# A change to a kernel

A Trainium2 kernel in Tile. Each change is traced through the code before it is run; then its result is given, and at the end why.

## The inputs

From the reference program:

~~~python
D_MODEL = 1024
BATCH = 1
SEQ = 2048
DEPTH = 1
MLSTM_HEADS = 4
MLSTM_HEAD_DIM = 128
MLSTM_WIDTH = MLSTM_HEADS * MLSTM_HEAD_DIM
MLSTM_CHUNK = 128
N_GATES = 4 * MLSTM_HEADS
MLA_HEADS = 4
QK_NOPE = 128
QK_ROPE = 64
V_HEAD = 128
Q_LORA = 256
KV_LORA = 128
MLA_WIDTH = MLA_HEADS * V_HEAD
Q_BLOCK = 128
ROPE_THETA = 10000.0
D_MIX = MLSTM_WIDTH + MLA_WIDTH
OFF_Q = 0
OFF_K = OFF_Q + MLSTM_WIDTH
OFF_V = OFF_K + MLSTM_WIDTH
OFF_O = OFF_V + MLSTM_WIDTH
OFF_G = OFF_O + MLSTM_WIDTH
OFF_CQ = OFF_G + N_GATES
OFF_CKV = OFF_CQ + Q_LORA
OFF_KR = OFF_CKV + KV_LORA
IN_COLS = OFF_KR + QK_ROPE
D_FF = 2816
CONV_WIDTH = 3
PLE_DIM = 256
EPS = 1e-6
kernel_name = 'hybrid_mlstm_mla_convffn_block'
_drawn_inputs = setup_inputs
def setup_inputs(seed: int = 0) -> dict:
    key = jax.random.key(seed)
    ks = jax.random.split(key, 24)
    f32 = jnp.float32
    def nrm(k, shape, scale):
        return jax.random.normal(k, shape, f32) * scale
    def gain(k, shape):
        return 1.0 + 0.02 * jax.random.normal(k, shape, f32)
    gate_i = nrm(ks[4], (DEPTH, 2, MLSTM_HEADS), 0.1)
    gate_f = jnp.linspace(3.0, 6.0, MLSTM_HEADS, dtype=f32) + nrm(ks[5], (DEPTH, 2, MLSTM_HEADS), 0.1)
    b_gates = jnp.stack([gate_i, gate_f], axis=2).reshape(DEPTH, N_GATES)
    return {
        'x': nrm(ks[0], (BATCH, SEQ, D_MODEL), 1.0),
        'p': nrm(ks[1], (DEPTH, BATCH, SEQ, PLE_DIM), 1.0),
        'ln_mix_g': gain(ks[2], (DEPTH, D_MODEL)),
        'w_in': nrm(ks[3], (DEPTH, D_MODEL, IN_COLS), D_MODEL ** -0.5),
        'b_gates': b_gates,
        'conv_qk_w': nrm(ks[6], (DEPTH, CONV_WIDTH, 2 * MLSTM_WIDTH), CONV_WIDTH ** -0.5),
        'conv_qk_b': nrm(ks[7], (DEPTH, 2 * MLSTM_WIDTH), 0.02),
        'mlstm_norm_g': gain(ks[8], (DEPTH, MLSTM_WIDTH)),
        'q_norm_g': gain(ks[9], (DEPTH, Q_LORA)),
        'w_uq': nrm(ks[10], (DEPTH, Q_LORA, MLA_HEADS * (QK_NOPE + QK_ROPE)), Q_LORA ** -0.5),
        'kv_norm_g': gain(ks[11], (DEPTH, KV_LORA)),
        'w_ukv': nrm(ks[12], (DEPTH, KV_LORA, MLA_HEADS * (QK_NOPE + V_HEAD)), KV_LORA ** -0.5),
        'w_out': nrm(ks[13], (DEPTH, D_MIX, D_MODEL), D_MIX ** -0.5),
        'ln_ffn_g': gain(ks[14], (DEPTH, D_MODEL)),
        'w_up': nrm(ks[15], (DEPTH, D_MODEL, 2 * D_FF), D_MODEL ** -0.5),
        'conv_ffn_w': nrm(ks[16], (DEPTH, CONV_WIDTH, 2 * D_FF), CONV_WIDTH ** -0.5),
        'conv_ffn_b': nrm(ks[17], (DEPTH, 2 * D_FF), 0.02),
        'w_down': nrm(ks[18], (DEPTH, D_FF, D_MODEL), D_FF ** -0.5),
        'ple_norm_g': gain(ks[19], (DEPTH, D_MODEL)),
        'w_ple_gate': nrm(ks[20], (DEPTH, D_MODEL, D_MODEL), D_MODEL ** -0.5),
        'w_ple_proj': nrm(ks[21], (DEPTH, PLE_DIM, D_MODEL), PLE_DIM ** -0.5),
        'ple_post_g': gain(ks[22], (DEPTH, D_MODEL)),
        'final_g': gain(ks[23], (D_MODEL,)),
    }
def setup_inputs(seed=0):
    import zlib
    import numpy as np
    out = dict(_drawn_inputs(seed))
    spreads = {}
    factors = {'ln_mix_g': 4.211,
     'conv_qk_b': 64.0,
     'mlstm_norm_g': 31.963,
     'q_norm_g': 8.0,
     'kv_norm_g': 8.0,
     'ln_ffn_g': 4.344,
     'conv_ffn_b': 4.432,
     'ple_norm_g': 64.0,
     'ple_post_g': 56.512,
     'final_g': 8.462}
    for name, (base, spread) in spreads.items():
        noise = np.random.default_rng([zlib.crc32(name.encode()), seed]).standard_normal(out[name].shape)
        drawn = base * np.exp(spread * noise) if base else spread * noise
        out[name] = __import__('jax').numpy.asarray(drawn.astype(out[name].dtype))
    for name, factor in factors.items():
        out[name] = (out[name] * factor).astype(out[name].dtype)
    return out
~~~

## The kernel

This version passes the check below. Parts that the changes do not touch are left out, as marked.

~~~python
# ... lines 1 to 4 stand in the diff
from concourse import mybir
from concourse.masks import make_identity
from concourse._compat import with_exitstack
F32 = mybir.dt.float32
F32R = mybir.dt.float32r
BF16 = mybir.dt.bfloat16
AF = mybir.ActivationFunctionType
ALU = mybir.AluOpType
# ... lines 13 to 15 left out
P = 128
S = 2048
D = 1024
KT = D // P
NT = S // P
NH = 4
W_IN_COLS = 2512
OFF_K = 512
OFF_V = 1024
OFF_O = 1536
OFF_R = 2048
NREST = W_IN_COLS - OFF_R
# ... lines 28 to 31 left out
SB = 512
# ... lines 33 to 36 left out
def pause(n):
    for _ in range(n):
        yield
def _f(ap):
    return ap.bitcast(F32)
def _rot(kind, idx):
    idx = list(idx)
    i = 0
    while True:
        yield f"{kind}{idx[i % len(idx)]}"
        i += 1
class Block:
    def __init__(self, ctx, tc, d):
        self.ctx, self.tc, self.nc, self.d = ctx, tc, tc.nc, d
        nc = self.nc
        self.px = ctx.enter_context(tc.tile_pool(name="px", bufs=1))
        self.pw = ctx.enter_context(tc.tile_pool(name="pw", bufs=1))
        self.cst = ctx.enter_context(tc.tile_pool(name="cst", bufs=1))
        self.sm1 = ctx.enter_context(tc.tile_pool(name="sm1", bufs=1))
        self.smp = ctx.enter_context(tc.tile_pool(name="smp", bufs=12))
        self.place = ctx.enter_context(tc.tile_pool(name="place", bufs=1))
        self.dram = ctx.enter_context(tc.tile_pool(name="dram", bufs=1, space=DRAM))
        self.ident = self.cst.tile([P, P], F32, name="ident")
        make_identity(nc, self.ident)
        self.nhalf = self.cst.tile([P, 8], F32, name="nhalf")
        nc.vector.memset(self.nhalf, -0.5)
        self.gt = self.cst.tile([P, 16, 16], F32, name="gt")
        dt = self.dram.tile
        self.qk_d = dt([NT, P, 8, P], F32, name="qk_d")
        self.v_d = dt([NT, P, 512], F32, name="v_d")
        self.o_d = dt([NT, P, 512], F32, name="o_d")
# ... lines 68 to 73 stand in the diff
        self.row_d = dt([P, 2, P], F32, name="row_d")
        self.r_d = dt([S], F32, name="r_d")
        self.y_d = dt([NT, P, 8, P], F32, name="y_d")
        self.h1_d = dt([NT, P, D], F32, name="h1_d")
        self.x2_d = dt([P, KT, S], F32, name="x2_d")
        self.t_d = dt([2, 4, P, 4, 512], F32, name="t_d")
# ... lines 80 to 82 left out
    def at(self, tag, shape, dt=F32, name=None):
        pool = {"x": self.px, "w": self.pw}.get(tag[0], self.place)
        return pool.tile(shape, dt, name=name or f"pl_{tag}", tag=tag)
# ... lines 86 to 88 left out
    def split(self, src, hi, lo, act=True, sub=None):
        nc = self.nc
        if act:
            nc.scalar.copy(hi, src)
        else:
            nc.vector.tensor_copy(hi, src)
        (sub or nc.vector).tensor_tensor(lo, src, _f(hi), op=ALU.subtract)
    def split_g(self, src, g, hi, lo):
        nc = self.nc
        nc.scalar.activation(hi, src, AF.Copy, scale=g)
        nc.vector.scalar_tensor_tensor(lo, src, g, _f(hi), op0=ALU.mult, op1=ALU.subtract)
    def mm3(self, out, lh, ll, rh, rl, first, last, more=False):
        mm = lambda *a, **k: self.nc.tensor.matmul(*a, **k, skip_group_check=more)
        mm(out, ll, rh, start=first, stop=False)
        mm(out, lh, rl, start=False, stop=False)
        mm(out, lh, rh, start=False, stop=last)
# ... lines 105 to 111 left out
    def row_bcast(self, tile_, ap, n):
        self.nc.sync.dma_start(tile_, ap.unsqueeze(0).broadcast_to([P, n]))
        return tile_
    def run(self, out):
        def pools(es, side, *names):
            for n, b in names:
                setattr(self, "p" + n, es.enter_context(self.tc.tile_pool(
                    name=n, bufs=b, space=PSUM, side=side, reuse_waits="tile")))
# ... lines 120 to 137 left out
    def bank(self, shape=None, name="bk"):
        return self.psc.tile(shape or [P, 512], F32, name=name, tag="sc")
    def tbank(self, shape=None, name="tb"):
        return self.ptr.tile(shape or [P, 4, P], F32, name=name, tag="tr")
    def in_proj(self):
        nc, d = self.nc, self.d
        xh = [[self.at(f"x{4 * c + 2 * f}", [P, 4, 512], F32R, f"xh{c}{f}") for f in range(2)] for c in range(4)]
        xl = [[self.at(f"x{4 * c + 2 * f + 1}", [P, 4, 512], F32R, f"xl{c}{f}") for f in range(2)] for c in range(4)]
        wrot, rrot, trot, srot = _rot("w", range(9)), _rot("w", range(9, 13)), _rot("t", range(4)), _rot("s", range(3))
        w_in = d["w_in"][0].rearrange("(a b p) c -> a p b c", b=2, p=P)
        def load_w(c0, n, before=None):
            out, raws = [], []
            def load(k2):
                raw = self.at(next(rrot), [P, 2, 512], name="wraw")
                nc.sync.dma_start(raw[:, :, :n], w_in[k2, :, :, c0:c0 + n])
                raws.append(raw)
            if before:
                for k2 in range(3):
                    load(k2)
                before()
            for k2 in range(KT // 2):
                if k2 == len(raws):
                    load(k2)
                raw = raws[k2]
                for b in range(2):
                    w = self.at(next(wrot), [P, 2, 512], F32R, "wsp")
                    self.split_g(raw[:, b, :n], gcol[:, 2 * k2 + b:2 * k2 + b + 1], w[:, 0, :n], w[:, 1, :n])
                    out.append(w)
            return out
# ... lines 167 to 194 left out
        def rest(st):
            ps = nat(st, ws, NREST)
            rx = rcol[:, st:st + 1]
            for i, o in ((0, st), (8, NT - 1 - st)):
                nc.vector.scalar_tensor_tensor(self.gt[:, i:i + 8, o], ps[:, i:i + 8], rx, bg[:, i:i + 8],
# ... lines 200 to 202 left out
            sc = self.at(next(srot), [P, 6, 32], name="sc6")
# ... lines 204 to 222 left out
            return nn
        def turn_rest(st, nn):
# ... lines 225 to 231 stand in the diff
        nc.sync.dma_start(gcol, d["g_turned"])
        rcol = self.cst.tile([P, NT], F32, name="rcol")
# ... lines 234 to 241 left out
        ws = load_w(OFF_R, NREST, lambda: split_x(0, xq[0]))
        ssq_x(0, xq.pop(0))
        for st in range(NT + LAG_X):
            if st + 1 < NT:
                xq[st + 1] = load_x(st + 1)
            if st == 0:
                gn = self.at("t5", [P, 384], name="gn")
                self.row_bcast(gn[:, 0:256], d["q_norm_g"][0], 256)
                self.row_bcast(gn[:, 256:384], d["kv_norm_g"][0], 128)
                bg = self.row_bcast(self.cst.tile([P, 16], F32, name="bg"), d["b_gates"][0], 16)
# ... lines 252 to 258 left out
        ws = load_w(OFF_V, 512)
        for st in range(NT):
            ps = nat(st, ws, 512)
            if st < LAG_R:
                turn_rest(NT - LAG_R + st, nq.pop(NT - LAG_R + st))
            t = self.at(next(trot), [P, 512], name="vo")
            nc.vector.tensor_scalar(t, ps, rcol[:, st:st + 1], None, op0=ALU.mult)
            nc.sync.dma_start(self.v_d[st], t)
        ws = load_w(OFF_O, 512)
        go = self.row_bcast(self.at("t6", [P, 512], name="go"), d["mlstm_norm_g"][0], 512)
        for st in range(NT):
            ps = nat(st, ws, 512)
            t = self.at(next(trot), [P, 512], name="vo")
# ... lines 272 to 274 left out
        cw = self.at("w13", [32, P], name="cw")
        nc.sync.dma_start(cw[0:24], d["conv_qk_w"][0].rearrange("t (j p) -> (t j) p", p=P))
        nc.sync.dma_start(cw[24:32], d["conv_qk_b"][0].rearrange("(j p) -> j p", p=P))
        pc = self.tbank([P, 32])
        nc.tensor.transpose(pc, cw, self.ident[:32, :32])
# ... lines 280 to 286 stand in the diff
            nc.sync.dma_start(raw, d["w_in"][0, :, j * P:(j + 1) * P].rearrange("(k p) c -> p k c", p=P))
            out = []
            for f in range(2):
                w = self.at(next(wrot), [P, 4, 2, P], F32R, "wqk")
                for k in range(4):
                    kt = 4 * f + k
                    self.split_g(raw[:, kt], gcol[:, kt:kt + 1], w[:, k, 0], w[:, k, 1])
# ... lines 294 to 308 stand in the diff
                                               op0=ALU.mult, op1=ALU.add)
# ... lines 310 to 360 stand in the diff
        pool, tag = ((self.ptr, "tr"), (self.ppv, "pv"), (self.ptr, "tr"), (self.pml, "ml"))[self.ng % 4]
        return pool.tile(shape or [P, 512], F32, name=name, tag=tag)
    def load_kr(self):
        raws = []
        for c in range(2):
            raws.append(self.at(("w5", "w7")[c], [P, 1024], name="krr"))
            self.nc.sync.dma_start(raws[c], self.rest_d[:, 3, c * 1024:(c + 1) * 1024])
        return raws
    def split_kr(self, raws):
        self.kr2, self.krl = [self.at(f"x{14 + i}", [P, S], F32R, f"kr{i}") for i in range(2)]
        for c in range(4):
            sl = slice(c * 512, (c + 1) * 512)
            self.split(raws[c // 2][:, (c % 2) * 512:(c % 2) * 512 + 512], self.kr2[:, sl], self.krl[:, sl])
    def load_kv(self, i, place):
        raw = self.at(place, [P, 1024], name="kvr")
        hs = slice((i % 2) * 1024, (i % 2) * 1024 + 1024)
        self.nc.sync.dma_start(raw, self.vv_d.rearrange("p k c -> p (k c)")[:, hs] if i // 2 else self.rest_d[:, 2, hs])
        return raw
    def split_kv(self, raws, quarters):
        for i in quarters:
            a = i // 2
            if i % 2 == 0:
                t = [self.at(f"x{12 - 2 * a + b}", [P, S], F32R, f"kv{a}{b}") for b in range(2)]
                if a:
                    self.vh, self.vl = t
                else:
                    self.kh, self.kl = t
# ... lines 388 to 395 stand in the diff
        uq = self.at("w3", [P, NH, 256], name="uqt")
        nc.sync.dma_start(uq, d["w_uq_turned"])
        uk, uv = [self.at(("t4", "t5")[i], [P, NH, P], name="ukvt") for i in range(2)]
        for i, t in enumerate((uk, uv)):
            nc.sync.dma_start(t, d["w_ukv_turned"][:, i])
        self.wqr = []
        for kt in range(2):
            r = self.at(("w13", "w4")[kt], [P, 768], name="wqr")
            nc.sync.dma_start(r, d["w_uq"][0, kt * P:(kt + 1) * P, :])
            self.wqr.append(r)
        def load(h):
            r = self.at("w8", [P, D], name="wor")
            nc.sync.dma_start(r, d["w_out"][0, 512 + h * P:512 + (h + 1) * P, :])
            return r
        raw = load(0)
        yield from pause(3)
        for kt in range(2):
            ps = self.gbank([P, NH, P])
            for h in range(NH):
                mm(ps[:, h], uq[:, h, kt * P:(kt + 1) * P], uk[:, h], start=True, stop=True)
            nc.scalar.copy(self.wqr[kt].rearrange("p (h c) -> p h c", h=NH)[:, :, 0:P], ps)
            yield
        for h in range(NH):
            wh, wl = [self.at(t, [P, D], F32R, "woa") for t in ("w5", "w7")]
            self.split(raw, wh, wl)
            if h + 1 < NH:
                raw = load(h + 1)
            us = self.at(f"s{h % 2}", [P, 2, P], F32R, "uvs")
            self.split(uv[:, h], us[:, 0], us[:, 1])
# ... lines 425 to 433 left out
    def q_up(self):
        nc, d = self.nc, self.d
        wq = []
        for kt in range(2):
# ... lines 438 to 445 left out
        raw = load(0)
        for _ in range(3):
            yield
        for c in range(8):
            sl = slice(c * 256, (c + 1) * 256)
# ... lines 451 to 461 left out
            for t in range(2):
# ... lines 463 to 482 left out
                for i in range(2):
                    h = 2 * t + i
                    ws = slice(h * 192, h * 192 + P)
# ... lines 486 to 498 left out
    def gates(self):
        nc = self.nc
        gt = self.gt.rearrange("p (r f h) c -> p r f h c", r=2, f=2)
# ... lines 502 to 505 left out
        slots = iter([m[:, i] for m in mem for i in range(m.shape[1])])
# ... lines 507 to 532 left out
        pt = pbank()
# ... lines 534 to 556 left out
        pt = self.pml.tile([P, 2, 16], F32, name="gps", tag="ml")
        nc.tensor.matmul(pt, sel, mg, start=True, stop=True)
# ... lines 559 to 566 left out
        pt = self.pml.tile([P, 16], F32, name="gps", tag="ml")
# ... lines 568 to 571 left out
        pt = pbank()
# ... lines 573 to 597 left out
        pt = pbank()
        nc.tensor.transpose(pt, sb, self.ident)
        V.tensor_copy(cols["s"], pt)
    def mlstm(self):
        nc = self.nc
        mm = nc.tensor.matmul
        hc = lambda n, r, j: self.cols[n].rearrange("p (r c h) -> p r c h", r=2, h=NH)[:, r, j]
        mbank = lambda s: self.pml.tile(s, F32, name="mb", tag="ml")
        def load_v(c):
            v1 = self.at(f"t{c % 2}", [P, NH, 129], name="v1")
            nc.sync.dma_start(v1[:, :, 0:P], self.v_d[c].rearrange("p (h e) -> p h e", h=NH))
            nc.vector.memset(v1[:, :, P:129], 1.0)
            return v1
        def turn_k(kn, kT):
            pk = mbank([P, NH, P])
            for h in range(NH):
                nc.tensor.transpose(pk[:, h, :], kT[:, h, :], self.ident)
            nc.scalar.copy(kn, pk)
        def state(r, j, kk, v1, old, new):
            kn, kw = kk[:, 0], kk[:, 1]
            nc.vector.scalar_tensor_tensor(kw, kn, KSCALE, hc("w", r, j).unsqueeze(2).broadcast_to([P, NH, P]),
                                           op0=ALU.mult, op1=ALU.mult)
            yield from pause(3)
            for hp in range(2):
                ps = mbank([P, 2, 256])
                for i in range(2):
                    h = hp * 2 + i
                    mm(ps[:, i, 0:129], kw[:, h, :], v1[:, h, :], start=True, stop=True)
# ... lines 626 to 629 left out
                                                   op0=ALU.mult, op1=ALU.add)
                yield from pause(2)
# ... lines 632 to 641 stand in the diff
            yield
            new = self.at(f"t{4 + (c - 1) % 2}", [P, NH, 129], name="cb")
            yield from state(1, NT - 1 - c, kk, v1, cb, new)
# ... lines 645 to 648 left out
        for c in range(NT):
            qk = self.at(f"w{5 + c % 2}", [P, 8, P], name="qk")
            nc.sync.dma_start(qk, self.qk_d[c])
            v1 = load_v(c)
# ... lines 653 to 655 left out
            for r in range(2):
# ... lines 657 to 659 left out
                nc.sync.dma_start(rw.rearrange("p h a t -> p (h a t)"), rsrc.unsqueeze(0).broadcast_to([P, D]))
                rows.append(rw)
            og = self.at("t6", [P, 512], name="og")
            nc.sync.dma_start(og, self.o_d[c])
            if c < NT - 1:
                kk = self.at("w12", [P, 2, NH, P], name="kk")
# ... lines 666 to 669 left out
            mk2 = self.at("w9", [P, 2, NH, P], name="mk")
# ... lines 671 to 692 left out
            for r in range(2):
                j = c if r == 0 else NT - 1 - c
                for hp in range(2):
# ... lines 696 to 712 left out
                    yield from pause(3)
            if c < NT - 1:
                cn = self.at(f"t{2 + (c + 1) % 2}", [P, NH, 129], name="cf")
                yield from state(0, c, kk, v1, cf, cn)
# ... lines 717 to 724 left out
            yield from pause(4)
            pt = mbank([P, NH, P])
            for h in range(NH):
                nc.tensor.transpose(pt[:, h, :], hh[:, h, :], self.ident)
# ... lines 729 to 740 stand in the diff
            qv[h, pr] = q
        def split_q(h, pr):
            q = qv[h, pr]
            self.split(_f(q[:, 2]), q[:, 0], q[:, 1])
        class Tile:
            pass
        def score_bank(s, kb):
            h, qt = s.h, s.qt
            q = qv[h, qt // 2]
            o = (qt % 2) * P
            ks = slice(kb * 512, (kb + 1) * 512)
            ps = self.bank()
            mm(ps, q[:, 1, o:o + P], kh[:, ks], start=True, stop=False)
            mm(ps, q[:, 3, o:o + P], self.krl[:, ks], start=False, stop=False)
            mm(ps, q[:, 0, o:o + P], kl[:, ks], start=False, stop=False)
            mm(ps, q[:, 3, o:o + P], self.kr2[:, ks], start=False, stop=False)
            mm(ps, q[:, 0, o:o + P], kh[:, ks], start=False, stop=True)
            nc.vector.tensor_reduce(s.mx[:, kb:kb + 1], ps, axis=AX.X, op=ALU.max)
            s.banks.append(ps)
        def start(h, qt):
            s = Tile()
            s.h, s.qt, s.banks, s.p = h, qt, [], []
            s.mx = self.stat(4, "mx")
            return s
        def soft(s):
            s.nm = self.stat(1, "nm")
            nc.vector.tensor_reduce(s.nm, s.mx, axis=AX.X, op=ALU.max)
            nc.vector.tensor_scalar(s.nm, s.nm, -ASCALE, None, op0=ALU.mult)
            s.rs = self.stat(4, "rs")
        def expo(s, kb):
            if kb % 2 == 0:
                s.pe = self.at(next(prot), [P, 2, 512], name="pe")
            nc.scalar.activation(s.pe[:, kb % 2], s.banks[kb], AF.Exp, bias=s.nm, scale=ASCALE,
# ... lines 774 to 782 stand in the diff
                pts.append(self.at(next(ptrot), [P, 2, 4, 256], F32R, "pt"))
            t = self.tbank()
            for j in range(4):
                nc.tensor.transpose(t[:, j, :], s.p[kb][:, j * P:(j + 1) * P], self.ident)
            self.split(t, pts[kb][:, 0, :, o:o + P], pts[kb][:, 1, :, o:o + P])
        def pv(w, half):
            h, pr, pts = w.h, w.pr, w.pts
            if half == 0:
                w.ps = self.ppv.tile([P, 256], F32, name="ppv", tag="pv")
            vh, vl = self.vh, self.vl
            for kb in (2 * half, 2 * half + 1):
                for j in range(4):
                    kt = kb * 4 + j
                    ks = slice(kt * P, (kt + 1) * P)
# ... lines 797 to 814 stand in the diff
            due[0] += rate
            if due[0] >= 1:
# ... lines 817 to 835 stand in the diff
                load_q(seq[i + 3][0], seq[i + 3][1] // 2)
            nxt = start(*seq[i + 1]) if i + 1 < len(seq) else None
            if qt % 2 == 0 and i + 2 < len(seq):
                split_q(seq[i + 2][0], seq[i + 2][1] // 2)
            if nxt is None:
                self.ps0 = self.pml.tile([P, 512], F32, name="wo0", tag="ml")
                self.out_mm(self.ps0, self.y0, range(4), slice(0, 512))
            for op in order:
                if op == ".":
                    pump()
                elif op[0] == "s" and nxt:
                    score_bank(nxt, int(op[1]))
                elif op[0] == "t":
                    transp(cur, int(op[1]), pts)
                elif op == "X" and nxt:
# ... lines 851 to 857 stand in the diff
                    pend.h, pend.pr, pend.pts = h, qt // 2, pts
                    pv(pend, 0)
                elif op == "V" and pend is not None:
                    pv(pend, 1)
            if qt % 2:
# ... lines 863 to 868 stand in the diff
        nc = self.nc
        ssq = self.stat(1, "nt_s")
# ... lines 871 to 873 left out
    def transpose_out(self, xn, otag, dst, two=True):
        nc = self.nc
        if two:
            pt = self.two([P, KT, P], "nt_p")
            pt = (pt[:, 0:4], pt[:, 4:8])
        else:
            pt = (self.tbank(), self.tbank())
        xo = self.at(otag, [P, KT, P], name="nt_o")
        for f in range(2):
            for j in range(4):
                kt = f * 4 + j
                nc.tensor.transpose(pt[f][:, j, :], xn[:, kt * P:(kt + 1) * P], self.ident)
            nc.scalar.copy(xo[:, f * 4:f * 4 + 4], pt[f])
        nc.sync.dma_start(dst, xo)
    def load_wo(self, k):
        nc = self.nc
        raw = self.at("w13" if k < 4 else ("w13", "w12")[k % 2], [P, D], name="wor")
        nc.sync.dma_start(raw, self.d["w_out"][0, k * P:(k + 1) * P, :] if k < 4 else self.wo_d[k - 4])
        w = self.at(f"x{k}", [P, 2, D], F32R, f"wo{k}")
        self.split(raw, w[:, 0], w[:, 1])
        self.wo.append(w)
# ... lines 895 to 900 stand in the diff
            return y[:, :, 0:4], y[:, :, 4:8]
        ys = []
        for f in range(2):
            ys.append(self.at(("w4", "w9")[f], [P, 2, 4, P], F32R, "yhl"))
            self.split(yr[:, 4 * f:4 * f + 4], ys[f][:, 0], ys[f][:, 1])
        return ys
    def out_mm(self, ps, y, ks, fs):
        for k in ks:
            w = self.wo[k]
            yk = y[k // 4][:, :, k % 4]
            self.mm3(ps, yk[:, 0], yk[:, 1], w[:, 0, fs], w[:, 1, fs], k == 0, k == KT - 1)
    def out_proj(self):
# ... lines 913 to 917 left out
        for k in range(4, KT):
            self.load_wo(k)
# ... lines 920 to 927 stand in the diff
            if c == 5:
                self.load_taps()
            if c == 8:
# ... lines 931 to 940 stand in the diff
                self.up_prep(0)
                self.up_load(1)
            for hf in range(2):
                fs = slice(hf * 512, (hf + 1) * 512)
                begun = c == 0 and hf == 0
                ps = self.ps0 if begun else self.bank()
                self.out_mm(ps, y, range(4 if begun else 0, KT), fs)
# ... lines 948 to 953 left out
            y, xt = nxt
# ... lines 955 to 963 left out
    def ffn_taps(self):
# ... lines 965 to 968 left out
        for a, cw in enumerate(self.cw):
            pc = self.tbank([P, nct])
            nc.tensor.transpose(pc, cw, self.ident[:nct, :nct])
            nc.vector.tensor_copy(self.taps[:, a, :], pc)
    OPX = {"B11": (8, 9), "T1": (12, 13), "T2": (14, 15), "B21": (0, 1), "T3": (2, 3), "T4": (4, 5), "B22": (6, 7)}
    PAIRS = (("w3", "w4"), ("x10",), ("w5", "w6"), ("x11",), ("w8", "w9"))
# ... lines 975 to 980 stand in the diff
                kt, o = k + i // 2 * 4, t0 + i % 2 * SB
                r.append(self.at(f"t{i}", [P, SB], name="tsum"))
# ... lines 983 to 1004 stand in the diff
                o = b * 2 * SB + (int(n[2]) - 1) * SB
                src = self.x2_d[:, (int(n[1]) - 1) * 4 + k, o:o + SB]
            self.nc.sync.dma_start(raw, src)
            self.split(raw, hi[:, k], lo[:, k])
            yield
    def up_load(self, i):
        nc = self.nc
        b, c = divmod(i, NC2)
        w = lambda half, k0, k1: self.d["w_up"][0, k0 * P:k1 * P, (half * NC2 + c) * P:(half * NC2 + c + 1) * P].rearrange(
            "(k p) c -> p k c", p=P)
        tags = ("w12", "w13", "w0", "w1")
        self.raw = getattr(self, "raw", {})
        if b == 0:
            g, v = [self.at(t, [P, KT, P], name="fwr") for t in tags[i % 2 * 2:i % 2 * 2 + 2]]
            nc.sync.dma_start(g, w(0, 0, KT))
            nc.sync.dma_start(v, w(1, 0, KT))
            self.raw[i] = g, v
            return
        g = self.at(tags[0], [P, KT, P], name="fwr")
        nc.sync.dma_start(g, w(0, 0, KT))
        v = self.at(tags[1], [P, 4, P], name="fwr")
        nc.sync.dma_start(v, w(1, 4, KT))
# ... lines 1027 to 1029 left out
        self.raw[i] = g, v, sv, sg
    def up_pair(self, src):
        self.npair = getattr(self, "npair", -1) + 1
        tags = self.PAIRS[self.npair % 5]
        if len(tags) == 1:
            t = self.at(tags[0], [P, 2, D], F32R, "fw2")
            hi, lo = t[:, 0], t[:, 1]
        else:
            hi, lo = [self.at(t, [P, D], F32R, "fw1") for t in tags]
        self.split(src, hi, lo)
        return [(hi[:, o:o + SB], lo[:, o:o + SB]) for o in (0, SB)]
    def up_prep(self, i):
# ... lines 1042 to 1044 left out
        raw = self.raw.pop(i)
# ... lines 1046 to 1054 left out
        else:
            sv, sg = flat(raw[1]), g
            lo, hi = slice(0, SB), slice(SB, D)
# ... lines 1058 to 1070 left out
    def up(self):
# ... lines 1072 to 1074 left out
        T = slice(0, SB), slice(SB, 2 * SB)
        class Pair:
            pass
        def prod(out, w, x, more=False):
            wh, wl = w
            xh, xl = self.xop[x]
# ... lines 1081 to 1091 left out
        def conv(s):
            b, c = divmod(s.i, NC2)
            ts = []
            for half, u in enumerate((s.ug, s.uv)):
                ct = half * NC2 + c
                if b:
                    nc.vector.tensor_copy(u[:, 0:2], edge[:, ct])
                else:
                    nc.vector.memset(u[:, 0:2], 0.0)
                t = self.at(("w7", "w11")[half], [P, 2 * SB], name="fgv")
                nc.scalar.activation(t, u[:, 0:2 * SB], AF.Identity, bias=taps[:, 3, ct:ct + 1], scale=taps[:, 0, ct:ct + 1])
                for tap in (1, 2):
                    nc.vector.scalar_tensor_tensor(t, u[:, tap:tap + 2 * SB], taps[:, tap, ct:ct + 1], t,
                                                   op0=ALU.mult, op1=ALU.add)
                nc.scalar.copy(edge[:, ct], u[:, 2 * SB:2 * SB + 2])
                if half == 0:
                    nc.scalar.activation(t, t, AF.Silu)
                ts.append(t)
            tt(ts[1], ts[1], ts[0], op=ALU.mult)
            if b:
                nc.sync.dma_start(self.hid_d[c, :, 2 * SB - 1:4 * SB - 1], ts[1])
            else:
                nc.sync.dma_start(self.hid_d[c, :, 0:2 * SB - 1], ts[1][:, 1:])
        def turn(s, f):
# ... lines 1116 to 1119 left out
            for j in range(4):
                kt = f * 4 + j
# ... lines 1122 to 1126 left out
        sums = self.sums(1)
        for i in range(n):
            b, c = divmod(i, NC2)
            first, last = i == 0, i == NC2 - 1
# ... lines 1131 to 1151 left out
            prod(s.y, s.ops["S2"], "T2")
            s.ug = self.at(f"u{i % 2}", [P, 2 * SB + 2], name="ug")
            tt(s.ug[:, 2 + SB:2 + 2 * SB], s.p1, s.y, op=ALU.add)
            if first:
                load(0, "T3")
            if last:
                load(1, "T2")
# ... lines 1159 to 1163 left out
            nc.scalar.copy(s.ug[:, 2:2 + SB], x)
# ... lines 1165 to 1168 left out
            if prev:
                conv(prev)
            prod(s.y, s.ops["S3"], "T3", True)
            s.uv = self.at("u2", [P, 2 * SB + 2], name="uv")
            tt(s.uv[:, 2 + SB:2 + 2 * SB], s.p1, s.y, op=ALU.add)
            tt(s.uv[:, 2 + SB:2 + 2 * SB], s.uv[:, 2 + SB:2 + 2 * SB], s.z, op=ALU.add)
            if first:
                load(0, "T4")
                load(0, "B22")
            if last:
                load(1, "T3")
# ... lines 1180 to 1185 stand in the diff
        e = self.cst.tile([P, 2, nct], F32, name="elast")
        self.hl = self.cst.tile([P, NC2], F32, name="hlast")
        tt(e[:, 0], edge[:, :, 0], taps[:, 0], op=ALU.mult)
        tt(e[:, 1], edge[:, :, 1], taps[:, 1], op=ALU.mult)
        tt(e[:, 0], e[:, 0], taps[:, 3], op=ALU.add)
        tt(e[:, 0], e[:, 0], e[:, 1], op=ALU.add)
# ... lines 1192 to 1202 stand in the diff
            nc.sync.dma_start(raw[:, :, :m], self.hid_d[2 * j:2 * j + 2, :, b * SB:b * SB + m].rearrange("c p t -> p c t"))
            if m < SB:
                for i in range(2):
                    nc.vector.tensor_copy(raw[:, i, m:SB], self.hl[:, 2 * j + i:2 * j + i + 1])
# ... lines 1207 to 1218 stand in the diff
            hid.append(load_hid(0, j))
        for b in range(nb):
            last = b == nb - 1
# ... lines 1222 to 1228 stand in the diff
                if c == NC2 // 2:
# ... lines 1230 to 1236 stand in the diff
                for t in range(SB // P):
                    ts = slice(t * P, (t + 1) * P)
                    for hf in range(2):
                        fs = slice(hf * 512, (hf + 1) * 512)
                        self.mm3(acc[t][:, fs], h[:, 0, ts], h[:, 1, ts], w[:, 0, fs], w[:, 1, fs], c == 0, c == NC2 - 1)
                if c % 2 and not last:
                    nxt.append(load_hid(b + 1, c // 2))
            hid, nxt = nxt, []
# ... lines 1245 to 1248 left out
        for _ in ple:
            pass
    def ple(self, out):
        nc, d = self.nc, self.d
        def load_w(src, k, place):
            raw = self.at(next(self.rrot), [P, D], name="pwr")
            nc.sync.dma_start(raw, src[k * P:(k + 1) * P, :])
            w = self.at(f"x{place}", [P, 2, D], F32R, "pw")
            self.split(raw, w[:, 0], w[:, 1])
            return w
        def prep_p(st):
# ... lines 1260 to 1262 left out
            self.split(pt, ph[:, 0], ph[:, 1])
# ... lines 1264 to 1273 left out
        def turn_x(st, xn):
            x = self.at(f"x{14 + st % 2}", [P, 2, D], F32R, "x3s")
            pt = self.two([P, KT, P], "nt_p")
            for f in range(2):
                for j in range(4):
                    kt = f * 4 + j
# ... lines 1280 to 1298 left out
        for st in range(NT):
# ... lines 1300 to 1311 left out
            gt = self.at(("w8", "w9")[e], [P, D], name="gate")
# ... lines 1313 to 1373 left out
~~~

## The check

Each version is built for the chip and then run in the instruction-level simulator with its race detector on. The run must end, and the outputs must be finite and agree with the reference within bounds. A version can fail by a data race, a semaphore race, a deadlock, NaN or inf, wrong values, a read of memory that it has not written, or a refusal by the build. The simulator fills memory that was never written with NaN and refuses most reads of bytes that still belong to an earlier tile. Tile gives a tile its slot at its first write; tiles of one tag take their slots in the order in which the code first writes them, while other ready work may be reordered; a deadlock over slots is found when the kernel is built.

## Change 1, to the kernel above

~~~diff
--- before.py
+++ after.py
@@ -1,4 +1,5 @@
 from contextlib import ExitStack
+import itertools
 from itertools import chain
 import concourse.bass as bass
 import concourse.tile as tile
@@ -68,6 +69,7 @@
         self.rest_d = dt([P, 4, S], F32, name="rest_d")
         self.q_d = dt([NH, 8, P, 2, 256], F32, name="q_d")
         self.vv_d = dt([P, NT, P], F32, name="vv_d")
+        self.ri_d = dt([NT, NH, P], F32, name="ri_d")
         self.wo_d = dt([NH, P, D], F32, name="wo_d")
         self.cb_d = dt([NT, P, NH, 129], F32, name="cb_d")
         self.kn_d = dt([NT, P, NH, P], F32, name="kn_d")
@@ -225,7 +227,7 @@
             pt = self.ppv.tile([P, 4, P], F32, name="rtp", tag="pv")
             for j in range(4):
                 nc.tensor.transpose(pt[:, j, :], nn[:, j * P:(j + 1) * P], self.ident)
-            rt = self.at("t6", [P, 4, P], name="rt")
+            rt = self.at(f"u{st % 2}", [P, 4, P], name="rt")
             nc.scalar.copy(rt, pt)
             nc.sync.dma_start(self.rest_d[:, :, st * P:(st + 1) * P], rt)
         gcol = self.cst.tile([P, KT], F32, name="gcol")
@@ -280,7 +282,7 @@
         cwt = self.cst.tile([P, 4, 8], F32, name="cwt")
         nc.vector.tensor_copy(cwt.rearrange("p a b -> p (a b)"), pc)
         H = S // 2
-        side, due = chain(self.absorb(), self.gates(), self.q_up()), 0.0
+        side = chain(self.absorb(), self.gates(), self.q_up())
         urot, wrot = _rot("u", (0, 1, 2)), _rot("w", (6, 9, 10, 11))
         def load_qk(j):
             raw = self.at("w12", [P, KT, P], name="wraw")
@@ -294,15 +296,35 @@
                 out.append(w)
             return out
         rrow = [self.row_bcast(self.at(f"w{i}", [P, H], name="rrow"), self.r_d[i * H:(i + 1) * H], H) for i in range(2)]
-        def pump(due):
-            due += 1.17
-            while due >= 1:
+        due = [0.0]
+        def pump():
+            due[0] += 1.26
+            while due[0] >= 1:
                 next(side, None)
-                due -= 1
-            return due
-        def conv(j, u, c):
+                due[0] -= 1
+        def block(j, c, bank):
+            ws, h = wqk[j], c // 2
+            if (j, h) not in us:
+                u = us[j, h] = self.at(next(urot), [P, H + 2], name="u")
+                e = h * (H + 1)
+                nc.vector.memset(u[:, e:e + 1], 0.0)
+            ps = bank()
+            for kt in range(KT):
+                f, k = divmod(kt, 4)
+                self.mm3(ps, ws[f][:, k, 0], ws[f][:, k, 1], xh[c][f][:, k, :], xl[c][f][:, k, :],
+                         kt == 0, kt == KT - 1)
+                if kt % 2 and kt < KT - 1:
+                    pump()
+            o = (c % 2) * 512
+            nc.vector.tensor_tensor(us[j, h][:, 1 + o:513 + o], ps, rrow[h][:, o:o + 512], op=ALU.mult)
+            if c in (1, 2) and (j, 1 - h) in us:
+                u = us[j, 0], us[j, 1]
+                nc.vector.tensor_copy(u[1][:, 0:1], u[0][:, H:H + 1])
+                nc.vector.tensor_copy(u[0][:, H + 1:H + 2], u[1][:, 1:2])
+            pump()
+        def conv(j, c):
             t = self.at(next(trot), [P, 512], name="ct")
-            uu, o = u[c // 2], (c % 2) * 512
+            uu, o = us[j, c // 2], (c % 2) * 512
             nc.scalar.activation(t, uu[:, o:o + 512], AF.Identity, bias=cwt[:, 3, j:j + 1], scale=cwt[:, 0, j:j + 1])
             for tap in (1, 2):
                 nc.vector.scalar_tensor_tensor(t, uu[:, o + tap:o + tap + 512], cwt[:, tap, j:j + 1], t,
@@ -310,51 +332,48 @@
             nc.scalar.activation(t, t, AF.Silu)
             nc.sync.dma_start(self.qk_d[4 * c:4 * c + 4, :, j, :].rearrange("c p t -> p c t"),
                               t.rearrange("p (c t) -> p c t", t=P))
+        us, wqk = {}, {0: load_qk(0)}
         with self.tc.manual_schedule(engines={mybir.EngineType.PE}):
-            nxt = load_qk(0)
-            for j in range(8):
-                ws = nxt
-                if j < 7:
-                    nxt = load_qk(j + 1)
-                else:
-                    kr = self.load_kr()
-                    kv = [self.load_kv(i, w) for i, w in enumerate(("w8", "w13", "w9", "w12"))]
-                u = [self.at(next(urot), [P, H + 2], name="u") for _ in range(2)]
-                nc.vector.memset(u[0][:, 0:1], 0.0)
-                nc.vector.memset(u[1][:, H + 1:H + 2], 0.0)
-                order = range(4) if j < 7 else (3, 2, 1, 0)
-                for c in order:
-                    ps = self.bank()
-                    for kt in range(KT):
-                        f, k = divmod(kt, 4)
-                        self.mm3(ps, ws[f][:, k, 0], ws[f][:, k, 1], xh[c][f][:, k, :], xl[c][f][:, k, :],
-                                 kt == 0, kt == KT - 1)
-                        if kt % 2 and kt < KT - 1:
-                            due = pump(due)
-                    o = (c % 2) * 512
-                    nc.vector.tensor_tensor(u[c // 2][:, 1 + o:513 + o], ps, rrow[c // 2][:, o:o + 512], op=ALU.mult)
-                    if c == 1:
-                        nc.vector.tensor_copy(u[1][:, 0:1], u[0][:, H:H + 1])
-                    if c == 2:
-                        nc.vector.tensor_copy(u[0][:, H + 1:H + 2], u[1][:, 1:2])
-                    due = pump(due)
-                    if c != order[0] and (j < 7 or c > 0):
-                        conv(j, u, c - 1 if j < 7 else c + 1)
-                    if j == 7 and c == 3:
-                        self.split_kr(kr)
-                    if j == 7 and c == 2:
-                        for _ in self.split_kv(kv, range(2)):
-                            pass
-                if j < 7:
-                    conv(j, u, 3)
-        for _ in side:
-            pass
+            for j in range(6):
+                wqk[j + 1] = load_qk(j + 1)
+                for c in range(4):
+                    block(j, c, self.bank)
+                    if c:
+                        conv(j, c - 1)
+                conv(j, 3)
+            block(6, 3, self.bank)
+            wqk[7] = load_qk(7)
+            block(6, 2, self.bank)
+            for _ in side:
+                pass
+            kr = self.load_kr()
+            keys = [self.load_kv(i, w) for i, w in enumerate(("w8", "w13"))]
+            block(7, 3, self.bank)
+            conv(6, 3)
+            self.split_kr(kr)
+            block(7, 2, self.bank)
+            self.split_kv(keys, range(2))
+            block(6, 1, self.bank)
+            conv(6, 2)
+            conv(7, 3)
+            att = self.attend_begin()
+            next(att)
+            vals = [self.load_kv(2 + i, w) for i, w in enumerate(("w5", "w7"))]
+            block(6, 0, self.bank)
+            conv(6, 1)
+            conv(6, 0)
+            next(att)
+            block(7, 1, self.gbank)
+            conv(7, 2)
+            next(att)
+            block(7, 0, self.gbank)
+            conv(7, 1)
+            conv(7, 0)
         def tail():
-            for c in (1, 0):
-                conv(7, u, c)
+            for i in range(2):
+                self.split_kv(vals, (2 + i,))
                 yield
-            yield from pause(4)
-            yield from self.split_kv(kv, range(2, 4))
+            yield from pause(6)
         return tail()
     def gbank(self, shape=None, name="gb"):
         self.ng = getattr(self, "ng", -1) + 1
@@ -388,8 +407,7 @@
             hi, lo = (self.vh, self.vl) if a else (self.kh, self.kl)
             for e in range(2):
                 sl = slice((i % 2) * 1024 + e * 512, (i % 2) * 1024 + e * 512 + 512)
-                self.split(raws[i][:, e * 512:e * 512 + 512], hi[:, sl], lo[:, sl])
-                yield
+                self.split(raws[i % 2][:, e * 512:e * 512 + 512], hi[:, sl], lo[:, sl])
     def absorb(self):
         nc, d = self.nc, self.d
         mm = nc.tensor.matmul
@@ -632,10 +650,14 @@
         cb = self.at(f"t{4 + (NT - 1) % 2}", [P, NH, 129], name="cb")
         nc.vector.memset(cb, 0.0)
         nc.sync.dma_start(self.cb_d[NT - 1], cb)
-        for c in range(NT - 1, 0, -1):
+        def load_k(c):
             kT = self.at(f"w{5 + c % 2}", [P, NH, P], name="kTb")
             nc.sync.dma_start(kT, self.qk_d[c, :, 4:8, :])
-            v1 = load_v(c)
+            return kT, load_v(c)
+        nxt = load_k(NT - 1)
+        yield from pause(5)
+        for c in range(NT - 1, 0, -1):
+            kT, v1 = nxt if c == NT - 1 else load_k(c)
             kk = self.at(("w9", "w12")[c % 2], [P, 2, NH, P], name="kk")
             turn_k(kk[:, 0], kT)
             nc.sync.dma_start(self.kn_d[c], kk[:, 0])
@@ -729,12 +751,11 @@
             nc.scalar.copy(hy[:, 1], pt)
             nc.sync.dma_start(self.y_d[c, :, 0:4, :], hy[:, 1])
             yield
-    def attend(self, side):
+    def attend_begin(self):
         nc = self.nc
         mm = nc.tensor.matmul
-        prot, ptrot = _rot("w", (0, 1, 2)), _rot("x", (8, 9, 4, 5, 6, 7))
-        kh, kl, qv = self.kh, self.kl, {}
-        self.wo = []
+        prot, kh, kl, qv = _rot("w", (2, 1, 0)), self.kh, self.kl, {}
+        rsums = self.gt.rearrange("p a b -> p (a b)")
         def load_q(h, pr):
             q = self.at(f"w{4 - pr % 2}", [P, 4, 256], F32R, "q_t")
             nc.sync.dma_start(_f(q[:, 2:4]), self.q_d[h, pr])
@@ -774,9 +795,32 @@
                                  accum_out=s.rs[:, kb:kb + 1])
             s.p.append(s.pe[:, kb % 2])
             if kb == 3:
-                ri = rsums[:, s.h * NT + s.qt:s.h * NT + s.qt + 1]
+                ri = rsums[:, s.qt * NH + s.h:s.qt * NH + s.h + 1]
                 nc.vector.tensor_reduce(ri, s.rs, axis=AX.X, op=ALU.add)
                 nc.vector.reciprocal(ri, ri)
+        self.steps = load_q, split_q, score_bank, start, soft, expo
+        load_q(0, 0)
+        load_q(0, 1)
+        split_q(0, 0)
+        yield
+        self.first = cur = start(0, 0)
+        for kb in range(4):
+            score_bank(cur, kb)
+        soft(cur)
+        for kb in range(2):
+            expo(cur, kb)
+        yield
+        for kb in range(2, 4):
+            expo(cur, kb)
+        yield
+    def attend(self, side):
+        nc = self.nc
+        mm = nc.tensor.matmul
+        load_q, split_q, score_bank, start, soft, expo = self.steps
+        rsums = self.gt.rearrange("p a b -> p (a b)")
+        ptrot = chain(itertools.islice(_rot("x", (8, 9, 4, 5, 6, 7, 0, 1, 2, 3)), 110), _rot("x", (8, 9, 4, 5, 6, 7)))
+        class Tile:
+            pass
         def transp(s, kb, pts):
             o = (s.qt % 2) * P
             if s.qt % 2 == 0:
@@ -797,18 +841,12 @@
                     self.mm3(w.ps, vh[:, ks], vl[:, ks], pts[kb][:, 0, j, :], pts[kb][:, 1, j, :],
                              kt == 0, kt == NT - 1)
             if half == 1:
-                pb = self.tbank([P, 2, P])
-                for i in range(2):
-                    k = h * NT + 2 * pr + i
-                    nc.tensor.transpose(pb[:, i, :], rsums[:, k:k + 1].broadcast_to([P, P]), self.ident)
                 rb = self.at(f"s{pr % 3}", [P, 2, P], name="ya")
-                nc.scalar.copy(rb, pb)
-                nc.vector.tensor_tensor(rb, rb, w.ps.rearrange("p (a t) -> p a t", a=2), op=ALU.mult)
+                nc.scalar.copy(rb, w.ps.rearrange("p (a t) -> p a t", a=2))
                 for i in range(2):
                     nc.sync.dma_start(self.y_d[2 * pr + i, :, 4 + h, :], rb[:, i])
         seq = [(h, qt) for h in range(NH) for qt in range(NT)]
         order = "s0 E1 . s1 E2 . . t0 . s2 . E3 . t1 . s3 . . X e0 t2 . . t3 V . .".split()
-        first = [o for o in order if o[0] == 'e']
         rate = SIDE / (len(seq) * order.count("."))
         due = [0.0]
         def pump():
@@ -817,19 +855,19 @@
                 next(side, None)
                 due[0] -= 1
         rsums = self.gt.rearrange("p a b -> p (a b)")
-        load_q(0, 0)
-        split_q(0, 0)
-        load_q(0, 1)
-        cur = start(*seq[0])
-        for kb in range(4):
-            score_bank(cur, kb)
-        soft(cur)
-        for o in first:
-            expo(cur, int(o[1]))
+        def sums(half):
+            pt = self.tbank([NH * 8, P])
+            nc.tensor.transpose(pt, rsums[:, half * NH * 8:(half + 1) * NH * 8], self.ident)
+            o = self.at("u2", [NH * 8, P], name="ri")
+            nc.scalar.copy(o, pt)
+            nc.sync.dma_start(self.ri_d[half * 8:half * 8 + 8].rearrange("c h t -> (c h) t"), o)
+        cur, self.wo = self.first, []
         pts, pend = [], None
         for i, (h, qt) in enumerate(seq):
             if h == NH - 1 and qt in (4, 6, 8, 10):
                 self.load_wo(qt // 2 - 2)
+            if h == NH - 1 and qt == 9:
+                sums(0)
             if i == len(seq) - 2:
                 self.y0 = self.load_y(0)
             if qt % 2 == 1 and i + 3 < len(seq):
@@ -851,7 +889,7 @@
                     soft(nxt)
                 elif op[0] == "e" and nxt:
                     expo(nxt, int(op[1]))
-                elif op[0] == "E":
+                elif op[0] == "E" and i:
                     expo(cur, int(op[1]))
                 elif op == "V" and qt % 2:
                     pend = Tile()
@@ -863,6 +901,7 @@
                 pts = []
             cur = nxt
         pv(pend, 1)
+        sums(1)
         for _ in side:
             pass
     def norm_load(self, h, g, ssq_junk):
@@ -895,6 +934,9 @@
     def load_y(self, c):
         yr = self.at(f"w{5 + c % 2}", [P, 8, P], name="yr")
         self.nc.sync.dma_start(yr, self.y_d[c])
+        rb = self.row_bcast(self.at(f"u{c % 2}", [P, 512], name="rb"), self.ri_d[c].rearrange("h t -> (h t)"), 512)
+        ya = yr[:, 4:8].rearrange("p h t -> p (h t)")
+        self.nc.vector.tensor_tensor(ya, ya, rb, op=ALU.mult)
         if c:
             y = self.at(f"x{10 + c % 2}", [P, 2, 8, P], F32R, "yhl")
             self.split(yr, y[:, 0], y[:, 1])
@@ -920,8 +962,8 @@
         y, xt = self.y0, load_x(0)
         g2 = self.row_bcast(self.at("w10", [P, D], name="g2"), d["ln_ffn_g"][0], D)
         prev = None
-        self.orot = _rot("t", (4, 5)), _rot("t", range(6))
-        sums, b11 = self.sums(0), self.load_op(0, "B11")
+        self.orot = _rot("t", range(6))
+        sums = self.sums(0)
         for c in range(NT):
             if c + 1 < NT:
                 nxt = self.load_y(c + 1), load_x(c + 1)
@@ -931,10 +973,6 @@
                 self.ffn_taps()
             if 9 <= c < 13:
                 next(sums)
-                next(b11)
-            if c in (13, 14):
-                for _ in self.load_op(0, f"T{c - 12}"):
-                    pass
             if c == 12:
                 self.up_load(0)
             if c == 14:
@@ -975,6 +1013,8 @@
     def sums(self, b):
         nc = self.nc
         t0 = b * 2 * SB
+        if not b:
+            self.xop = {n: self.op_places(n) for n in ("B11", "T1", "T2")}
         for k in range(4):
             r = []
             for i in range(4):
@@ -983,22 +1023,26 @@
                 nc.sync.dma_start(r[i], self.x2_d[:, kt, o:o + SB])
             b11, b12, b21, b22 = r
             tt = nc.vector.tensor_tensor
+            put = lambda n, t: self.split(t, self.xop[n][0][:, k], self.xop[n][1][:, k])
+            if not b:
+                put("B11", b11)
             tt(b12, b12, b11, op=ALU.subtract)
             tt(b22, b22, b12, op=ALU.subtract)
             tt(b11, b22, b11, op=ALU.subtract)
             tt(b21, b21, b22, op=ALU.subtract)
+            if not b:
+                put("T1", b12)
+                put("T2", b22)
             for i, t in enumerate((b12, b22, b11, b21)):
-                nc.sync.dma_start(self.t_d[b, i, :, k], t)
+                if b or i > 1:
+                    nc.sync.dma_start(self.t_d[b, i, :, k], t)
             yield
+    def op_places(self, n):
+        return [self.at(f"x{x}", [P, 4, SB], F32R, f"op{e}") for x, e in zip(self.OPX[n], "hl")]
     def load_op(self, b, n):
-        hi, lo = [self.at(f"x{x}", [P, 4, SB], F32R, f"op{e}") for x, e in zip(self.OPX[n], "hl")]
-        if b:
-            self.xop[n] = hi, lo
-        else:
-            self.__dict__.setdefault("xop", {})[n] = hi, lo
-        rot = self.orot[b or n != "B11"]
+        hi, lo = self.xop[n] = self.op_places(n)
         for k in range(4):
-            raw = self.at(next(rot), [P, SB], name="opr")
+            raw = self.at(next(self.orot), [P, SB], name="opr")
             if n[0] == "T":
                 src = self.t_d[b, int(n[1]) - 1, :, k]
             else:
@@ -1180,6 +1224,8 @@
             if c in (6, 9, 12, 15) and b == 0:
                 next(sums)
             prev = s
+        self.wdown = self.down_weights()
+        self.wd0 = [self.wdown(c) for c in range(2)]
         rest(prev)
         conv(prev)
         nct = 2 * NC2
@@ -1192,11 +1238,19 @@
         nc.scalar.activation(e[:, 1, 0:NC2], e[:, 0, 0:NC2], AF.Silu)
         tt(self.hl, e[:, 1, 0:NC2], e[:, 0, NC2:nct], op=ALU.mult)
     HID = (8, 9, 12, 0, 1, 2, 3, 4, 5, 6, 7)
+    def down_weights(self):
+        self.wdrot, self.rrot = _rot("x", (14, 15, 13, 10, 11)), _rot("w", (0, 1))
+        def load_w(c):
+            raw = self.at(next(self.rrot), [P, D], name="fwr")
+            self.nc.sync.dma_start(raw, self.d["w_down"][0, c * P:(c + 1) * P, :])
+            w = self.at(next(self.wdrot), [P, 2, D], F32R, "fw")
+            self.split(raw, w[:, 0], w[:, 1])
+            return w
+        return load_w
     def down(self, out):
         nc, d = self.nc, self.d
         nb = S // SB
-        wrot, rrot, hrot = _rot("x", (14, 15, 13, 10, 11)), _rot("w", (0, 1)), _rot("w", (12, 2, 3))
-        self.rrot = rrot
+        load_w, hrot = self.wdown, _rot("w", (12, 2, 3))
         def load_hid(b, j):
             raw = self.at(next(hrot), [P, 2, SB], name="hraw")
             m = SB - 1 if b == nb - 1 else SB
@@ -1207,12 +1261,6 @@
             h = self.at(f"x{self.HID[j]}", [P, 2, 2, SB], F32R, "hid")
             self.split(raw, h[:, 0], h[:, 1])
             return h
-        def load_w(c):
-            raw = self.at(next(rrot), [P, D], name="fwr")
-            nc.sync.dma_start(raw, d["w_down"][0, c * P:(c + 1) * P, :])
-            w = self.at(next(wrot), [P, 2, D], F32R, "fw")
-            self.split(raw, w[:, 0], w[:, 1])
-            return w
         self.g3 = self.row_bcast(self.at("w10", [P, D], name="g3"), d["ple_norm_g"][0], D)
         hid, nxt = [], []
         for j in range(NC2 // 2):
@@ -1222,7 +1270,7 @@
             if last:
                 ple = self.ple(out)
                 next(ple)
-                wrot = _rot("x", (13, 10, 11))
+                self.wdrot = _rot("x", (13, 10, 11))
             acc = [self.two([P, D], "facc") for _ in range(SB // P)]
             h1s = []
             for c in range(NC2):
@@ -1230,7 +1278,7 @@
                     for t, tag in enumerate(("w6", "w8", "w7", "w9")):
                         h1s.append(self.at(tag, [P, D], name="fh1"))
                         nc.sync.dma_start(h1s[t], self.h1_d[b * (SB // P) + t])
-                w = load_w(c)
+                w = self.wd0[c] if b == 0 and c < 2 else load_w(c)
                 if last and 11 <= c < 21:
                     next(ple)
                 h = hid[c // 2][:, :, c % 2]
~~~

### Trace

1. The diff, hunk by hunk.
- `itertools` import; a new DRAM tile `ri_d` [16, 4, 128].
- `turn_rest`: `rt` moves from tag t6 to u0/u1.
- QK projection: `block`/`conv` on a dict `us` (tags u0..u2) and `wqk` (w6, w9, w10, w11), with a new order for j=6 and j=7; `attend_begin` is interleaved; `gbank` is used for two blocks.
- `split_kv`: no yields, `raws[i % 2]`.
- `mlstm`: `load_k`, first load hoisted with `pause(5)`.
- `attend_begin`: `prot` over w2, w1, w0; `rsums` index is `qt * NH + h`.
- `attend`: `ptrot` is a chain of a ten-tag rotation (110 items) and a six-tag rotation over x; `sums(half)` through `tbank`, tag u2, to `ri_d`; `pv` no longer scales.
- `load_y`: multiplies by a broadcast row of `ri_d`, tags u0/u1.
- `sums(0)`/`op_places`: B11, T1 and T2 are written directly into x tags.
- `down_weights`: `wd0` is loaded before `rest(prev)`.

2. Halo columns in `block`/`conv`. For j<6, c runs 0..3. At c=1, `(j, 1)` is not in `us`, so nothing is copied; at c=2 both halo copies run after the product. `conv(j, 1)` follows `block(j, 2)`, so column H+1 exists. For j=6 the order is 3, 2, 1, 0: `block(6, 2)` skips the copy, `block(6, 1)` makes it, and `conv(6, 2)` comes after. `conv(6, 3)` reads columns 512..1025; 1025 is the memset at `e = h * (H + 1)`, and 512 comes from `block(6, 2)`. Every read has an earlier writer.

3. Are the u slots enough? Each j takes two of three, so j=0..5 consume 12 entries. Then us[6,1]=u0, us[7,1]=u1, us[6,0]=u2, us[7,0]=u0. The last is first written in `block(7, 1)`; the readers of us[6,1] are `conv(6, 3)` and `conv(6, 2)` plus the halo copies, all written before. No cycle.

4. The x tags under the early key loads. xh/xl for c=3 occupy x12..x15, and the last readers are `block(6, 3)` and `block(7, 3)`. `split_kr` (x14, x15) follows `block(7, 3)`; `split_kv(keys, range(2))` (x12, x13) follows `block(7, 2)`. The values go to x10, x11 (c=2), in `tail()`. Order is sound. `raws[i % 2]` gives keys[0], keys[1], vals[0], vals[1].

5. `attend_begin` against `rrow` (w0, w1). The first `pe` takes w2; the second, in the third `next(att)`, takes w1, whose `rrow[1]` was last read in `block(7, 2)`. w0 is taken only in `attend`, after `block(7, 0)`. The four score banks are followed by `gbank` blocks, which avoid tag sc.

6. `sums`. Half 0 covers columns 0..31, qt 0..7 for four heads, called at (3, 9), after `expo` of (3, 7). The transpose of [128, 32] gives [32, 128], row = qt·4+h, matching `"c h t -> (c h) t"`. `load_y(0)` is at (3, 14), after the write. In `load_y` the row (h t) meets `yr[:, 4:8]` as (h t). The normalisation is carried over correctly.

7. Does the new `ptrot` collide with `load_wo`? `transp` takes one tag per kb when `s.qt % 2 == 0`, so four per pair of query tiles, and 128 over 32 pairs. The first 110 come from (8, 9, 4, 5, 6, 7, 0, 1, 2, 3).
- Pair 0: tiles 0..3 at x8, x9, x4, x5. Pair 1: tiles 4..7 at x6, x7, x0, x1.
- Pair 24, (3, 0): tiles 96..99 at x0, x1, x2, x3.
- Pair 25, (3, 2): tiles 100..103 at x8, x9, x4, x5.
- Pair 26, (3, 4): i = 3·16+4 = 52, tiles 104..107 at x6, x7, x0, x1.
- Pair 27, (3, 6): tiles 108, 109 at x2, x3, then 110, 111 at x8, x9.

8. The weights: `if h == NH - 1 and qt in (4, 6, 8, 10): self.load_wo(qt // 2 - 2)`. At (3, 4) this is `load_wo(0)`, with `w = self.at(f"x{k}", ...)` at x0, written by `self.split(raw, w[:, 0], w[:, 1])`. The line stands at the top of iteration 52, before `for op in order`. So x0 is first written, in code order, by tile 96, then wo0, then tile 106 (kb=2 of the same iteration).

9. Can wo0 be released before tile 106? `out_mm` reads `self.wo[k]` with k=0 for every c of `out_proj`; the first such read is at the last iteration (`range(4)` with `self.ps0`), on `self.y0`. Pool `px` has `bufs=1`, so x0 has one slot. Tile 106 therefore waits for the release of wo0, which waits for the output projection of all 16 chunks. That projection reads `y_d[c]`, including head 3 from pair 26 on, written by `pv`, which reads tile 106. The wait is circular. As a cross-check, x1: tile 107 is in iteration 52 and wo1 comes at qt=6, later, so it is harmless; x2 and x3 (tiles 108, 109 at qt=6) precede wo2 and wo3 at qt=8 and 10. Only x0 is caught.

10. Could reordering rescue x0? Tiles of one tag are first written in code order, so tile 106 cannot overtake wo0. A ten-tag prefix ending anywhere from 100 to 106 would not have reached x0 again; 110 does.

11. Remaining places. `self.wdrot` is looked up at call time, so the replacement in `down` takes effect. `wd0` takes x14 and x15 ahead of `rest(prev)`; whether that still reads x14 or x15 is in lines left out. B11 is split before `b11` is overwritten, and T1/T2 after their final values.

12. Weighing: the numeric and ordering changes followed hold. The cycle on tag x0 between wo0 and pts tile 106 depends only on printed counts and on code order, so it should occur on every schedule, at the build. The forecast is a deadlock.

Verdict before the run: it deadlocks (chance of passing: 5 in 100).

### Result

The version deadlocked.

~~~text
DeadlockException: Deadlock detected!
Tile wor_12097 (needed by I-12098, InstDMACopy from kernel.py::930) is waiting for a slot of tag 'w13' of pool 'pw' (bufs=1); all of that tag's slots are held by wor_11801.
Tile cb_12809 (needed by I-12810, InstDMACopy from kernel.py::676) is waiting for a slot of tag 't5' of pool 'place' (bufs=1); all of that tag's slots are held by cb_11944.
Tile v1_12806 (needed by I-12807, InstDMACopy from kernel.py::626) is waiting for a slot of tag 't1' of pool 'place' (bufs=1); all of that tag's slots are held by v1_11941.
Tile yr_12923 (needed by I-12924, InstDMACopy from kernel.py::936) is waiting for a slot of tag 'w5' of pool 'pw' (bufs=1); all of that tag's slots are held by qk_12383.
Tile pt_11629 (needed by I-11635, InstTensorCopy from kernel.py::94) is waiting for a slot of tag 'x0' of pool 'px' (bufs=1); all of that tag's slots are held by wo0_11548.
Tile q_t_12232 (needed by I-12233, InstDMACopy from kernel.py::761) is waiting for a slot of tag 'w4' of pool 'pw' (bufs=1); all of that tag's slots are held by q_t_11683.
Tile wo1_11803 (needed by I-11804, InstTensorCopy from kernel.py::94) is waiting for a slot of tag 'x1' of pool 'px' (bufs=1); all of that tag's slots are held by pt_11647.
Tile tb_11769 (needed by I-11770, InstMatmult from kernel.py::830) is waiting for a slot of tag 'tr' of pool 'tr' (bufs=2); all of that tag's slots are held by tb_11630, tb_11760.
Tile rw0_12811 (needed by I-12812, InstDMACopy from kernel.py::682) is waiting for a slot of tag 'w7' of pool 'pw' (bufs=1); all of that tag's slots are held by rw0_12390.
Tile rw1_12813 (needed by I-12814, InstDMACopy from kernel.py::682) is waiting for a slot of tag 'w8' of pool 'pw' (bufs=1); all of that tag's slots are held by rw1_12392.
Tile mk_12398 (needed by I-12400, InstTensorScalarAffineSelect from kernel.py::698) is waiting for a slot of tag 'w9' of pool 'pw' (bufs=1); all of that tag's slots are held by mk_11954.
[cut]
~~~

## Trying a fix

Steps 7 to 9 found it: `pt_11629` is pts tile 106 in iteration 52, waiting for x0, held by `wo0_11548`, the `load_wo(0)` tile. The prefix 110 in `ptrot` sets it off. `wo1_11803` behind `pt_11647`, tile 107, and the other printed waits are likely its backlog; the message is cut.

~~~diff
--- before.py
+++ after.py
@@ -819,5 +819,5 @@
         load_q, split_q, score_bank, start, soft, expo = self.steps
         rsums = self.gt.rearrange("p a b -> p (a b)")
-        ptrot = chain(itertools.islice(_rot("x", (8, 9, 4, 5, 6, 7, 0, 1, 2, 3)), 110), _rot("x", (8, 9, 4, 5, 6, 7)))
+        ptrot = chain(itertools.islice(_rot("x", (8, 9, 4, 5, 6, 7, 0, 1, 2, 3)), 100), _rot("x", (8, 9, 4, 5, 6, 7)))
         class Tile:
             pass
~~~

Tiles 96 to 99 become the last on x0 to x3, before all four early weights. Tiles 100 to 105 keep their tags; 106 and 107 move to x8 and x9, whose tiles 100 and 101 are read in iteration 51. No six-tag reuse meets a half still pending. The remaining risk is the side work: `pause(5)` lengthens it, `SIDE` is not printed, and `ps0` takes tag ml in the last iteration. A pass is likelier than not. Chance of passing: 82 in 100.

The patched version passed the check.

The pass confirms that a prefix of 100 removes the deadlock for the check and that the side work causes no failure there, though it does not show in which iteration that work ends; the patched version was not run on a chip. It cures the fault with no dependence written by hand; items 106 and 107 now wait for the reads of items 100 and 101, which stand earlier in the code. It gives up items 106 to 109 on x0 to x3, so a little of the wider rotation. Moving `load_wo(0)` behind item 106's first write was another place, untested, as was each other hunk alone.

## Why change 1 failed

The deciding rule is stated with the check: a tag's tiles are first written in code order, and the slot goes with the first write. `bufs=1` on pool `px` is in the code, so a later tile of the tag needs the earlier one released.

Before the change `ptrot` used only x4 to x9, and the early `load_wo` calls only x0 to x3, so the two could not meet on a tag.

On a chip. The build stops while the instructions are being ordered, so no program exists and nothing reaches a chip.

The trace in hindsight. The forecast was right. Steps 7 to 9 decided it and hold on a recount: 128 items, pair 26 at x6, x7, x0, x1, and i = 52.

Step 9 calls x1 harmless; its row in the message fits a consequence of x0, but x1 alone was not run. Step 11 rested on left-out lines for `wd0` against `rest(prev)`. The patched version keeps `wd0`, the halo order, `sums` and the early key loads unchanged, which settles those doubts for the check.

To carry over. When a tag rotation is widened to slots that later hold long-lived tiles, count the rotation to its last item and compare each tag's final use with the first write of the long-lived tile. Then check whether that tile's release depends on the later item.
